# A change to a kernel

A Trainium2 kernel in raw Bass. Each change is traced through the code before it is run; then its result is given, and at the end why.

## The inputs

From the reference program:

~~~python
D_MODEL = 1024
BATCH = 1
SEQ = 256
DEPTH = 2
CHUNK = 64
HG_HEADS = 4
HG_DK = 128
HG_W = HG_HEADS * HG_DK
RET_HEADS = 4
RET_DK = 128
RET_DV = 256
RET_QK = RET_HEADS * RET_DK
RET_V = RET_HEADS * RET_DV
ML_HEADS = 4
ML_DK = 128
ML_DV = 256
ML_QK = ML_HEADS * ML_DK
ML_V = ML_HEADS * ML_DV
CONV_W = 4
D_FF = 4 * D_MODEL
EPS = 1e-6
GATE_CAP = 15.0
ROPE_BASE = 10000.0
N_EVEN = (DEPTH + 1) // 2
N_ODD = DEPTH // 2
EVEN_IN = 4 * HG_W + 2 * RET_QK + 2 * RET_V
EVEN_OUT = HG_W + RET_V
ODD_IN = 2 * ML_QK + 2 * ML_V + 2 * ML_HEADS
DEPTH_2 = 1
DN_HEADS = 4
DN_HEAD_DIM = 128
DN_WIDTH = DN_HEADS * DN_HEAD_DIM
DN_CONV = 4
DN_CHUNK = 64
MB_HEADS = 8
MB_HEAD_DIM = 64
MB_WIDTH = MB_HEADS * MB_HEAD_DIM
MB_BLOCK = 256
MB_TOPK = 3
MB_QCHUNK = 32
N_BRANCH = 2
IN_COLS = 4 * DN_WIDTH + 2 * DN_HEADS + 4 * MB_WIDTH + N_BRANCH * D_MODEL
NORM_EPS = 1e-6
_drawn_inputs = setup_inputs
def setup_inputs(seed=0):
    out = dict(first_inputs(seed))
    for name, value in second_inputs(seed + 1).items():
        if name != "x":
            out[name + "_2"] = value
    return out
def setup_inputs(seed=0):
    import zlib
    import numpy as np
    out = dict(_drawn_inputs(seed))
    spreads = {}
    factors = {'hg_lower_bound': 2.918,
     'od_conv_b': 7.428,
     'g_pre_2': 8.0,
     'g_post_2': 8.0,
     'a_log_2': 5.963,
     'dn_norm_g_2': 8.0}
    for name, (base, spread) in spreads.items():
        noise = np.random.default_rng([zlib.crc32(name.encode()), seed]).standard_normal(out[name].shape)
        drawn = base * np.exp(spread * noise) if base else spread * noise
        out[name] = jnp.asarray(drawn.astype(out[name].dtype))
    for name, factor in factors.items():
        out[name] = (out[name] * factor).astype(out[name].dtype)
    return out
~~~

## The kernel

This version passes the check below. Parts that the changes do not touch are left out, as marked.

~~~python
from contextlib import ExitStack
import numpy as np
import concourse.bass as bass
import concourse.mybir as mybir
from concourse.alu_op_type import AluOpType as ALU
F32 = mybir.dt.float32
F32R = mybir.dt.float32r
BF16 = mybir.dt.bfloat16
ACT = mybir.ActivationFunctionType
AX = mybir.AxisListType.X
P = 128
T = 256
TT = T // P
D = 1024
DC = D // P
EPS = 1e-6
# ... lines 17 to 157 left out
O_AT = dict(q=0, k=1024, v=2048, og=4096, w=6144, pt=7680, rows=9216, junk=13568, pre=15616, y=0)
# ... lines 159 to 169 left out
LEAD = dict(xs=8192, bias=4096, z=11264, r=17664)
GATE = dict(z=0, src=16, mag=24, e=32, q=40, q2=48, sp=56, sum=64, ealog=72)
GATE_ACC = dict(z=1536, sum=1568, m=1584, row=1664)
# ... lines 173 to 175 left out
def build(nc, weights, cols, rows, const, const_even, masks, x_in, out, stop=None):
    with ExitStack() as ctx:
        def sb(name, shape, dt=F32):
            return ctx.enter_context(nc.sbuf_tensor(name, shape, dt))
        def sem(name):
            return ctx.enter_context(nc.semaphore(name))
# ... lines 182 to 189 left out
        f_lo = sb("f_lo", [P, 2, 4, T], F32R)
        rowbuf = sb("rowbuf", [P, D])
        ada_acc = sb("ada_acc", [P, 2, 512])
        colbuf = sb("colbuf", [P, NCOL])
        cst = sb("cst", [P, C_W])
        msk = sb("msk", [P, P + 7 * 64 + 6 * 32], mybir.dt.uint16)
        stat = sb("stat", [P, 160])
        ada_col = sb("ada_col", [P, 16])
        gat = sb("gat", [P, 80])
        arena = sb("arena", [P, ARENA])
        lin = [ctx.enter_context(nc.psum_tensor(f"lin{i}", [P, 1024], F32)) for i in range(2)]
        acc = ctx.enter_context(nc.psum_tensor("acc", [P, 2048], F32))
        wg = h_hi[:, 8, 0:128].rearrange("p (k a m) -> p k a m", k=DC, a=2)
        wg_hi, wg_lo = wg[:, :, 0, :], wg[:, :, 1, :]
        def col(name, i=0, n=1, rows_=P):
            return colbuf[0:rows_, COL[name] + i:COL[name] + i + n]
        def const_of(name, rows_=P):
            return cst[0:rows_, C_AT[name][0]:C_AT[name][1]]
        ident, ones = const_of("ident"), const_of("ones")
        def gate_part(part):
            return part[:, 0, :, :].rearrange("p c t -> p (c t)")
        whole_ones = f_hi[:, 1, 0, 0:P]
        def gate(name, n=8):
            return gat[:, GATE[name]:GATE[name] + n]
        def level_mask(l):
            return msk[:, P + 64 * l:P + 64 * (l + 1)]
        def small_mask(l):
            at = P + 7 * 64 + 32 * l
            return msk[:, at:at + 32].rearrange("p (o t) -> p o t", o=1)
        def small_blocks(ap, r):
            return ap[32 * r:32 * r + 32, :].rearrange("p (n t) -> p n t", n=8)[:, :, 32 * r:32 * r + 32]
        def compact(ap, r):
            return ap[32 * r:32 * r + 32, :].rearrange("p (n t) -> p n t", n=8)
        def low(name, b, off=0):
            a = S_AT[name] + off
            return arena[64 * b:64 * b + 64, a:a + 512]
        def low_block(name, i, b, off=0):
            a = S_AT[name] + off + 64 * i
            return arena[64 * b:64 * b + 64, a:a + 64]
        def own_blocks(ap, b, at=None):
            c = 64 * b if at is None else at
            return ap[64 * b:64 * b + 64, :].rearrange("p (n t) -> p n t", n=8)[:, :, c:c + 64]
        def by_tile(ap):
            return ap.rearrange("p (t h) -> p t h", t=TT)
        def ev(name, n=1024, off=0):
            return arena[:, E_AT[name] + off:E_AT[name] + off + n]
        def ev_const(name):
            a, b = CE_AT[name]
            return arena[:, E_AT["even"] + a:E_AT["even"] + b]
        loaded = [sem(f"loaded{i}") for i in range(RAW)]
        x_loaded = [sem(f"x_loaded{i}") for i in range(TT)]
        first_loaded = sem("first_loaded")
        first_hi = sem("first_hi")
        first_lo = sem("first_lo")
        x_turned = sem("x_turned")
        x_r = sem("x_r")
        x_r_turned = sem("x_r_turned")
        z0_ready = sem("z0_ready")
        qs_ready = sem("qs_ready")
        turns_ready = sem("turns_ready")
        h_lo_done = sem("h_lo_done")
        warm_ready = sem("warm_ready")
        s_ident = sem("ident_loaded")
        s_small = sem("small_loaded")
        s_const = sem("const_loaded")
        s_even = sem("even_loaded")
        acc_done = sem("acc_done")
        s_row = sem("row_loaded")
        hi_done = sem("hi_done")
        tile_split = sem("tile_split")
        tile_used = sem("tile_used")
        lin_special = sem("lin_special")
        lin_free = [sem(f"lin_free{i}") for i in range(2)]
        act_step = sem("act_step")
        dve_step = sem("dve_step")
        ss_ready = sem("ss_ready")
        ms_ready = sem("ms_ready")
        sd_ready = sem("sd_ready")
        xn_ready = sem("xn_ready")
        ht_hi = sem("ht_hi")
# ... lines 270 to 275 stand in the diff
        ht_ready = sem("ht_ready")
        lead_done = sem("lead_done")
        z_out = sem("z_out")
        r_done = sem("r_done")
        rb_done = sem("rb_done")
        deg_done = sem("deg_done")
        deg_read = sem("deg_read")
        r_ready = sem("r_ready")
        tanh_done = sem("tanh_done")
        gates_done = sem("gates_done")
        gate_rows = sem("gate_rows")
        gates_summed = sem("gates_summed")
        gate_cast = sem("gate_cast")
        gate_split = sem("gate_split")
        z_gate = sem("z_gate")
        sp_ready = sem("sp_ready")
        cum_done = sem("cum_done")
        c_gate = sem("c_gate")
        crow_done = sem("crow_done")
        crow_ready = sem("crow_ready")
        wg_hi_ready = sem("wg_hi_ready")
        wg_ready = sem("wg_ready")
        abs_ready = sem("abs_ready")
        exp_ready = sem("exp_ready")
        rows_ready = sem("rows_ready")
        conv_ready = sem("conv_ready")
        taps_ready = sem("taps_ready")
        v_conv = sem("v_conv")
        silu_ready = sem("silu_ready")
        w_diff_ready = sem("w_diff_ready")
        w_exp_ready = sem("w_exp_ready")
        l2_sq = sem("l2_sq")
        l2_done = sem("l2_done")
        erow_ready = sem("erow_ready")
        kbg_ready = sem("kbg_ready")
        qg_ready = sem("qg_ready")
        at_ready = sem("at_ready")
        am_ready = sem("am_ready")
        zero_ready = sem("zero_ready")
        y_near = sem("y_near")
        p_done = sem("p_done")
        p_copied = sem("p_copied")
        lv_done = sem("lv_done")
        X_ready = sem("X_ready")
        Y_ready = sem("Y_ready")
        length_ready = sem("length_ready")
        norm_done = sem("norm_done")
        cols_done = sem("cols_done")
        cols_read = sem("cols_read")
        half_done = sem("half_done")
        turned_back = sem("turned_back")
        relu_ready = sem("relu_ready")
        cross_read = sem("cross_read")
        by_done = sem("by_done")
        by_read = sem("by_read")
        u_done = sem("u_done")
        v_ready = sem("v_ready")
        wt_ready = sem("wt_ready")
        s_done = sem("s_done")
        bs_done = sem("bs_done")
        bs_ready = sem("bs_ready")
        mx_ready = sem("mx_ready")
        be_ready = sem("be_ready")
        sig_ready = sem("sig_ready")
        mix_ready = sem("mix_ready")
        s_out = sem("s_out")
        f_gate_ready = sem("f_gate_ready")
        logf_ready = sem("logf_ready")
        diff_ready = sem("diff_ready")
        decay_ready = sem("decay_ready")
        z_ready = sem("z_ready")
        level_done = sem("level_done")
        level_free = sem("level_free")
        swap_ready = sem("swap_ready")
        rope_ready = sem("rope_ready")
        o_done = sem("o_done")
        o_used = sem("o_used")
        pt_ready = sem("pt_ready")
        sc_done = sem("sc_done")
        block = ctx.enter_context(nc.Block())
        def counter(eng):
            seen = {}
            def after(s, n=1):
                seen[s.name] = seen.get(s.name, 0) + n
                eng.wait_ge(s, seen[s.name])
# ... lines 361 to 376 left out
        def accumulated(eng, name, t, c):
            if t == 0 or c == 0:
                eng.wait_ge(acc_done, 3 * SUMS.index(name) + 2 * t + c + 1)
            else:
                eng.wait_ge(tile_used, ORDINAL[LAST[name]])
# ... lines 382 to 411 left out
        def _(pool):
# ... lines 413 to 415 left out
            for i in range({"even": 1, "mlp0": 2, "odd": 3, "mlp1": 4}.get(stop, 6)):
                if i == 5:
                    for o in range(1, 4):
# ... lines 419 to 421 left out
                        pool.tensor_tensor(v[:, :, o:T], v[:, :, o:T], tap[:, :, 0:T - o], ALU.add).then_inc(v_conv, 1)
# ... lines 423 to 435 left out
        def _(pe):
# ... lines 437 to 853 left out
            def row(i, base=O_AT["rows"]):
# ... lines 855 to 870 left out
            def to_columns(which, base, first=0):
                for i, w in enumerate(which):
                    for t in range(TT):
                        at = first + (i * TT + t) * H
                        mm = pe.transpose(acc[:, at:at + H], row(w, base)[:, t * P:(t + 1) * P], ident[0:H, 0:H])
# ... lines 876 to 886 left out
            turned_columns(GATE_ACC["row"], stat[:, 56:64]).then_inc(crow_done, 1)
            project_token_major("mv0", (1,))
            def maximum_columns():
                after(crow_ready)
                for t in range(TT):
                    at = GATE_ACC["m"] + t * H
                    mm = pe.transpose(acc[:, at:at + H], row(8)[:, t * P:(t + 1) * P], ident[0:H, 0:H])
# ... lines 894 to 934 left out
            def srow(i):
                return row(i, S_AT["rows"])
            def fill(name, half):
                (project_feature_major if name in ("dk", "dq", "dv", "bq", "bk") else project_token_major)(name, (half,))
            def sum_squares(src):
                after(l2_sq)
                for i in range(8):
                    for r in range(4):
                        mm = pe.matmul(acc[32 * r:32 * r + 32, i:i + 1], at(src, 32, i * P + 32 * r), ones[:, 0:1],
                                       start=True, stop=True)
                mm.then_inc(cols_done, 1)
# ... lines 946 to 957 left out
            def decay_turned():
                after(sp_ready)
                turned_columns(GATE_ACC["row"], gate("sum")).then_inc(crow_done, 1)
            last_lead()
            project_feature_major("dq", (0,), gates_turned)
            sum_squares("sqk")
# ... lines 964 to 970 left out
            def decay_rows():
# ... lines 972 to 976 left out
                sum_squares("sqq")
# ... lines 978 to 1123 left out
                            mm = pe.matmul(o, at("pt", 64, (3 * h + t + s) * P + 64 * b), at("bv", 64, s * 512 + h * 64),
                                           start=(s == 0), stop=(s == t))
            mm.then_inc(by_done, 1)
            fill("gm0", 1)
            fill("gm1", 0)
            after(o_used)
            transposes(["byt"], lambda c, t: at("ymb", P, t * 512 + c * P))
            late.clear()
            fill("gm1", 1)
            after(by_read)
            read_out(pe, "byt")
            def y_mix(c, t):
                return at("mix", P, t * D + c * P)
            def mixed_part(c):
                return f_hi[:, 0, c, :], f_lo[:, 0, c, :]
            for c in range(2):
                for n in range(2):
                    if c == 1 and n == 1:
                        after(mix_ready)
                        transposes(["y2a"], y_mix)
                    for t in range(TT):
                        mm = row_products(FIRST["mb_out"] + n, n, t, (c,), mixed_part, n == 0, n == 1,
                                          lambda t, c: c * 1024 + t * 512)
                    if c == 1:
                        mm.then_inc(tile_used, 1)
                if c == 0:
                    mm.then_inc(half_done, 1)
            for t in range(TT):
                for n in range(2):
                    mm = row_products(FIRST["out"] + n, n, t, range(2), chunk, n == 0, False)
                    if t == 1:
                        mm.then_inc(tile_used, 1)
                if t == 0:
                    after(mix_ready)
                    transposes(["y2b"], y_mix, 4)
            for t in range(TT):
                for c in range(2):
                    for n in range(2, 4):
                        mm = row_products(FIRST["out"] + n, n, t, (c,), chunk, False, n == 3)
                        if t == 1 and c == 1:
                            mm.then_inc(tile_used, 1)
                    if t == 0 or c == 0:
                        mm.then_inc(acc_done, 1)
        @block.scalar
        def _(act):
            after = counter(act)
            steps = [0]
            split_next = [0]
            def link(ins):
                steps[0] += 1
                ins.then_inc(act_step, 1)
                act.wait_ge(act_step, steps[0])
            def split_until(n):
                for j in range(split_next[0], min(n, n_tiles)):
                    if is_ada(j):
                        continue
                    o = ORDINAL[j]
                    act.wait_ge(loaded[j % RAW], 16 * (j // RAW + 1))
                    if o >= SPLIT:
                        act.wait_ge(tile_used, o - SPLIT + 1)
                    act.copy(w_hi[:, o % SPLIT, :], raw[:, j % RAW, :]).then_inc(hi_done, 1)
                split_next[0] = max(split_next[0], min(n, n_tiles))
            def ahead(name):
                split_until(past(name, 3))
            def root():
                after(ms_ready)
                s = root.width
                act.activation(stat[:, 32:32 + s], stat[:, 16:16 + s], ACT.Sqrt).then_inc(sd_ready, 1)
            def load_root():
                act.activation(stat[:, 159:160], ident[:, 0:1], ACT.Sqrt)
            def load_exp():
                act.activation(stat[:, 159:160], ident[:, 0:1], ACT.Exp)
            def tile_root(t):
                after(ms_ready)
                act.activation(stat[:, 32 + t:33 + t], stat[:, 16 + t:17 + t], ACT.Sqrt, scale=1.0 / D).then_inc(sd_ready, 1)
            def squares(src, t, c):
                at = 4096 + t * D + c * 512
                act.activation(arena[:, at:at + 512], src, ACT.Square, accum_out=stat[:, 2 * t + c:2 * t + c + 1]).then_inc(ss_ready, 1)
            def sum_squares(name, t, c):
                accumulated(act, name, t, c)
# ... lines 1204 to 1213 stand in the diff
                        after(x_done)
                        at = 4096 + t * D + c * 512
                        j = 4 + 2 * t + c
                        act.activation(arena[:, at:at + 512], x[:, t, c * 512:(c + 1) * 512], ACT.Square,
                                       accum_out=stat[:, j:j + 1]).then_inc(xx_ready, 1)
                def x_root(t):
                    after(ms_ready)
                    act.activation(stat[:, 34 + t:35 + t], stat[:, 18 + t:19 + t], ACT.Sqrt, scale=1.0 / D).then_inc(sd_ready, 1)
                def h_part(t, b):
                    after(xt_done)
                    for k in range(4 * b, 4 * b + 4):
                        src = pair(names[t])[:, k * P:(k + 1) * P]
                        if bias is None:
                            ins = act.activation(h_hi[:, k, t * P:(t + 1) * P], src, ACT.Identity, scale=gain(k), bias=0.0)
                        else:
                            at = LEAD["bias"] + t * D + k * P
                            ins = act.activation(arena[:, at:at + P], src, ACT.Identity, scale=gain(k), bias=bias(k))
                    ins.then_inc(ht_hi if bias is None or b == 0 else freed(names[t]), 1)
                split_until(past(name, 2) if bias is None else LAST[name])
                load_root()
                for c in range(2):
                    sum_squares(name, 0, c)
                tile_root(0)
                if bias is None:
                    sum_squares(name, 1, 0)
                    h_part(0, 0)
                    h_part(0, 1)
                    sum_squares(name, 1, 1)
                    tile_root(1)
                    h_part(1, 0)
                    h_part(1, 1)
                    split_until(past(name, 3))
                    for t in range(TT):
                        x_squares(t)
                        x_root(t)
                else:
                    x_squares(0)
                    x_root(0)
                    split_until(past(name, 1))
                    h_part(0, 0)
                    h_part(0, 1)
                    sum_squares(name, 1, 0)
                    split_until(past(name, 2))
                    sum_squares(name, 1, 1)
                    tile_root(1)
                    split_until(past(name, 3))
                    x_squares(1)
                    x_root(1)
                    split_until(past(name, 4))
                    h_part(1, 0)
                    h_part(1, 1)
            def lead_out(name, t, func, scaled=True):
                if t == 0:
                    after(lead_done)
                else:
                    act.wait_ge(tile_used, ORDINAL[LAST[name]])
                if scaled:
                    after(r_done)
                z = LEAD["z"] + t * 512
                act.activation(arena[:, z:z + 512], acc[:, t * 512:(t + 1) * 512], func,
                               scale=r_of(t) if scaled else 1.0).then_inc(z_out, 1)
            def gate_rows_out():
                after(gates_done)
                act.copy(arena[0:16, CROSS:CROSS + T], acc[0:16, 1536:1536 + T]).then_inc(gate_rows, 1)
            def all_partitions_out():
                after(rb_done)
                act.copy(arena[:, LEAD["r"]:LEAD["r"] + T], acc[:, 1024:1024 + T]).then_inc(r_ready, 1)
            def r_of(t):
                return stat[:, 10 + t:11 + t]
            def to_h(names, gain, bias=None, dst=h_hi, first=0):
                for i, name in enumerate(names):
                    filled(act, name)
                    for c in range(4):
                        k = first + 4 * i + c
                        ins = act.activation(dst[:, k, :], pair(name)[:, c * T:(c + 1) * T], ACT.Identity,
                                             scale=gain(k), bias=0.0 if bias is None else bias(k))
                        if c % 2 == 1:
                            ins.then_inc(ht_hi, 1)
            def head_squares(width, junk):
                for i in range(TT * H):
                    ins = act.activation(arena[:, junk + i * width:junk + (i + 1) * width], acc[:, i * width:(i + 1) * width], ACT.Square,
                                         accum_out=stat[:, i:i + 1])
                ins.then_inc(ss_ready, 1)
                root.width = TT * H
                root()
            def mlp(l):
# ... lines 1300 to 1303 left out
                for i in range(8):
# ... lines 1305 to 1320 left out
                    act.activation(f_hi[:, i % 2, :, :], r.rearrange("p (c t) -> p c t", c=4), ACT.Square).then_inc(f_hi_ready, 1)
# ... lines 1322 to 1326 left out
            act.activation(stat[:, 159:160], stat[:, 158:159], ACT.Sqrt)
            def first_high(ks):
                for k in ks:
                    if k % 2 == 0:
                        after(x_turned)
                    ins = act.activation(h_hi[:, k, :], acc[:, k * T:(k + 1) * T], ACT.Identity, scale=col("n0g", k), bias=0.0)
# ... lines 1333 to 1344 left out
            for t in range(TT):
                tile_root(t)
# ... lines 1347 to 1376 left out
            def scaled_out(name, dst, func=ACT.Copy):
                ahead(name)
                filled(act, name)
                for t in range(TT):
                    ins = act.activation(dst[:, t, :], pair(name)[:, t * 512:(t + 1) * 512], func, scale=r_of(t))
# ... lines 1382 to 1429 left out
            def row(i, base=O_AT["rows"]):
                return arena[0:H, base + i * T:base + (i + 1) * T]
            def conv_silu(dst, bias=None):
                after(conv_ready)
                silu(dst, bias)
            def silu(dst, bias=None):
                for b in range(4):
                    d = arena[:, dst + b * T:dst + (b + 1) * T]
                    ins = act.activation(d, d, ACT.Silu, bias=0.0 if bias is None else col(bias[0], bias[1] + b))
# ... lines 1439 to 1448 left out
            act.activation(gate("z", 16), gate("z", 16), ACT.Tanh, scale=1 / 15.0).then_inc(tanh_done, 1)
            copy_out("mq", arena[:, O_AT["pre"]:O_AT["pre"] + 1024])
            after(abs_ready)
            act.activation(gate("e"), gate("mag"), ACT.Exp, scale=-1.0).then_inc(exp_ready, 1)
# ... lines 1453 to 1466 left out
            act.activation(w, w, ACT.Exp, scale=-1.0).then_inc(w_exp_ready, 1)
# ... lines 1468 to 1484 left out
            def srow(i):
                return row(i, S_AT["rows"])
            def root_lengths():
                after(ms_ready)
                act.activation(stat[:, 32:40], stat[:, 16:24], ACT.Sqrt).then_inc(sd_ready, 1)
# ... lines 1490 to 1499 left out
            act.activation(at("sqk"), at("k"), ACT.Square).then_inc(l2_sq, 1)
            act.activation(gate("ealog", 4), col("alog", 0, 4), ACT.Exp)
            after(abs_ready)
            act.activation(gate("e"), gate("mag"), ACT.Exp, scale=-1.0).then_inc(exp_ready, 1)
# ... lines 1504 to 1513 left out
            act.activation(at("sqq"), at("q"), ACT.Square).then_inc(l2_sq, 1)
# ... lines 1515 to 1521 left out
            def taps(o):
                for b in range(4):
                    d = at("v", T, b * T) if o == 0 else at("pre", T, (o - 1) * 1024 + b * T)
                    ins = act.activation(d, at("pre", T, 2048 + b * T), ACT.Copy, scale=col("convd", (8 + b) * 4 + 3 - o))
# ... lines 1526 to 1542 left out
            for i in range(8):
                ins = act.activation(at("vb", P, i * P), pair("dvt")[:, i * P:(i + 1) * P], ACT.Copy, scale=stat[:, 128 + i:129 + i])
# ... lines 1545 to 1572 left out
            act.activation(at("wt", 512), acc[:, 512:1024], ACT.Copy, scale=-1.0).then_inc(wt_ready, 1)
# ... lines 1574 to 1582 left out
            for h in range(8):
                for t in range(TT):
                    s = at("s", P * (t + 1), h * 384 + t * P)
                    i = t * 8 + h
                    ins = act.activation(s, s, ACT.Exp, bias=stat[:, 16 + i:17 + i], accum_out=stat[:, 32 + i:33 + i])
# ... lines 1588 to 1600 left out
            load_root()
            last_residual("out")
            act.wait_ge(x_done, 4 * len(SUMS))
            act.dma_start(out[0, P:T, 512:D], x[:, 1, 512:D]).then_inc(s_out, 16)
        @block.vector
        def _(dve):
            after = counter(dve)
            steps = [0]
            split_next = [0]
            def link(ins):
                steps[0] += 1
                ins.then_inc(dve_step, 1)
                dve.wait_ge(dve_step, steps[0])
            def split_until(n):
                for j in range(split_next[0], min(n, n_tiles)):
                    r = raw[:, j % RAW, :]
                    if is_ada(j):
                        i, part = int(TILES[j][0][3:]), TILES[j][4] // 512
                        dve.wait_ge(loaded[j % RAW], 16 * (j // RAW + 1))
                        if i >= 2 and part == 0:
                            dve.wait_ge(lin_special, SPECIAL[f"ada{i - 2}"] + 1)
                        a = ada_acc[:, i % 2, :]
                        for k in range(4):
                            w = r[:, k * 512:(k + 1) * 512]
                            ck = stat[:, 48 + 4 * part + k:49 + 4 * part + k]
                            if part == 0 and k == 0:
                                link(dve.tensor_scalar(a, w, ck, None, ALU.mult))
                            elif k < 3:
                                link(dve.scalar_tensor_tensor(a, w, ck, a, ALU.mult, ALU.add))
                            else:
                                dve.scalar_tensor_tensor(a, w, ck, a, ALU.mult, ALU.add).then_inc(tile_split, 1)
                                dve.wait_ge(tile_split, j + 1)
                        continue
                    o = ORDINAL[j]
                    dve.wait_ge(hi_done, o + 1)
                    hi = w_hi[:, o % SPLIT, :]
                    dve.tensor_tensor(w_lo[:, j % RAW, :], r, hi.bitcast(F32), ALU.subtract).then_inc(tile_split, 1)
                split_next[0] = max(split_next[0], min(n, n_tiles))
            def ahead(name):
                split_until(past(name, 3))
            def root(n, width):
                after(ss_ready)
                dve.tensor_scalar(stat[:, 16:16 + n], stat[:, 0:n], 1.0 / width, EPS, ALU.mult, ALU.add).then_inc(ms_ready, 1)
                after(sd_ready)
                link(dve.reciprocal(stat[:, 0:n], stat[:, 32:32 + n]))
            def after_squares(t):
                after(ss_ready)
                dve.tensor_scalar(stat[:, 16 + t:17 + t], stat[:, 2 * t:2 * t + 1], stat[:, 2 * t + 1:2 * t + 2], EPS * D,
                                  ALU.add, ALU.add).then_inc(ms_ready, 1)
            def root_of(t):
                after(sd_ready)
                link(dve.reciprocal(stat[:, 8 + t:9 + t], stat[:, 32 + t:33 + t]))
            def tile_root(t, meanwhile=lambda: None):
                after_squares(t)
                meanwhile()
                root_of(t)
            def to_h(names, gain, bias=None, dst=(h_hi, h_lo), first=0):
                for i, name in enumerate(names):
                    for c in range(4):
                        if c % 2 == 0:
                            after(ht_hi)
                        k = first + 4 * i + c
                        src = pair(name)[:, c * T:(c + 1) * T]
                        hi = dst[0][:, k, :].bitcast(F32)
                        lo = dst[1][:, k, :]
                        if bias is None:
                            ins = dve.scalar_tensor_tensor(lo, src, gain(k), hi, ALU.mult, ALU.subtract)
                        else:
                            tmp = arena[:, 4096 + k * T:4096 + (k + 1) * T]
                            link(dve.tensor_scalar(tmp, src, gain(k), bias(k), ALU.mult, ALU.add))
                            ins = dve.tensor_tensor(lo, tmp, hi, ALU.subtract)
                    ins.then_inc(freed(name), 1)
            def gained(t, c):
                return arena[:, 6144 + t * D + c * 512:6144 + t * D + (c + 1) * 512]
            def row_gain(t, c, row):
                at = t * D + c * 512
                link(dve.tensor_tensor(gained(t, c), acc[:, at:at + 512], row[:, c * 512:(c + 1) * 512], ALU.mult))
            def updated(t):
                for c in range(2):
                    x_half = x[:, t, c * 512:(c + 1) * 512]
# ... lines 1681 to 1691 stand in the diff
                    after(xx_ready, 2)
                    dve.tensor_scalar(stat[:, 18 + t:19 + t], stat[:, 4 + 2 * t:5 + 2 * t], stat[:, 5 + 2 * t:6 + 2 * t], EPS * D,
                                      ALU.add, ALU.add).then_inc(ms_ready, 1)
                def x_scale(t):
                    after(sd_ready)
                    r = stat[:, 10 + t:11 + t]
                    dve.reciprocal(r, stat[:, 34 + t:35 + t]).then_inc(r_done, 1)
                    after(r_done)
                    if bias is not None:
                        at = LEAD["xs"] + t * D
                        dve.tensor_scalar(arena[:, at:at + D], x[:, t, :], r, None, ALU.mult).then_inc(xn_ready, 1)
                def h_part(t, b):
                    if bias is None or b == 0:
                        after(ht_hi)
                    else:
                        read_out(dve, names[t])
                    ks = range(4 * b, 4 * b + 4)
                    def of(part, k):
                        return part[:, k, t * P:(t + 1) * P]
                    def src(k):
                        return pair(names[t])[:, k * P:(k + 1) * P]
                    if bias is None:
                        for k in ks:
                            ins = dve.scalar_tensor_tensor(of(h_lo, k), src(k), gain(k), of(h_hi, k).bitcast(F32), ALU.mult, ALU.subtract)
                        ins.then_inc(ht_ready if b == 0 else freed(names[t]), 1)
                        return
                    at = LEAD["bias"] + t * D + 4 * b * P
                    whole = arena[:, at:at + 512].rearrange("p (k t) -> p k t", k=4)
                    hi, lo = (part[:, 4 * b:4 * b + 4, t * P:(t + 1) * P] for part in (h_hi, h_lo))
                    link(dve.tensor_copy(hi, whole))
                    dve.tensor_tensor(lo, whole, hi.bitcast(F32), ALU.subtract).then_inc(ht_ready, 1)
                split_until(past(name, 2) if bias is None else LAST[name])
                after(s_row, 16)
                after(ss_ready)
                row_gain(0, 0, row)
                tile_root(0, lambda: row_gain(0, 1, row))
                updated(0)
                if bias is None:
                    after(ss_ready)
                    row_gain(1, 0, row)
                    h_part(0, 0)
                    h_part(0, 1)
                    tile_root(1, lambda: row_gain(1, 1, row))
                    updated(1)
                    h_part(1, 0)
                    h_part(1, 1)
                    split_until(past(name, 3))
                    for t in range(TT):
                        x_mean(t)
                        x_scale(t)
                else:
                    x_mean(0)
                    x_scale(0)
                    split_until(past(name, 1))
                    h_part(0, 0)
                    h_part(0, 1)
                    after(ss_ready)
                    row_gain(1, 0, row)
                    split_until(past(name, 2))
                    tile_root(1, lambda: row_gain(1, 1, row))
                    updated(1)
                    split_until(past(name, 3))
                    x_mean(1)
                    x_scale(1)
                    split_until(past(name, 4))
                    h_part(1, 0)
                    h_part(1, 1)
            dve.memset(arena[:, WARM:WARM + 256], 0.0)
            dve.memset(stat[:, 158:159], 1.0).then_inc(warm_ready, 1)
            def first_low(c):
                w = slice(c * 1024, (c + 1) * 1024)
                return dve.tensor_tensor(w_lo[:, 0, w], raw[:, 0, w], w_hi[:, 0, w].bitcast(F32), ALU.subtract)
            def first_h_low(ks):
                for k in ks:
                    if k % 2 == 0:
                        after(ht_hi)
                    ins = dve.scalar_tensor_tensor(h_lo[:, k, :], acc[:, k * T:(k + 1) * T], col("n0g", k), h_hi[:, k, :].bitcast(F32),
                                                   ALU.mult, ALU.subtract)
                    if k % 2 == 1:
                        ins.then_inc(h_lo_done, 1)
# ... lines 1772 to 1791 left out
            for t in range(TT):
                after(ss_ready)
                after_squares(t)
            for t in range(TT):
                after(sd_ready)
# ... lines 1797 to 1801 left out
            def forget_bound():
                after(decay_ready)
                link(dve.tensor_tensor(stat[:, 84:88], stat[:, 72:76], stat[:, 76:80], ALU.add))
                link(dve.tensor_tensor(stat[:, 84:88], stat[:, 84:88], stat[:, 80:84], ALU.add))
                link(dve.reciprocal(stat[:, 84:88], stat[:, 84:88]))
                link(dve.tensor_tensor(stat[:, 84:88], stat[:, 72:76], stat[:, 84:88], ALU.mult))
                link(dve.tensor_scalar(stat[:, 60:64], stat[:, 84:88], -1.0, 1.0, ALU.mult, ALU.add))
# ... lines 1809 to 1818 left out
            for h in range(H):
                ins = dve.tensor_scalar(ev("Z0", T, h * T), ev("Z0", T, h * T), stat[:, 60 + h:61 + h], stat[:, 84 + h:85 + h],
                                        ALU.mult, ALU.add)
            ins.then_inc(f_gate_ready, 1)
            dve.wait_ge(f_gate_ready, 1)
            dve.tensor_scalar(ev("k"), ev("Z0"), -1.0, 1.0, ALU.mult, ALU.add).then_inc(z_ready, 1)
# ... lines 1825 to 1827 left out
            for h in range(H):
                ins = dve.tensor_tensor_scan(ev("b", T, h * T), const_of("reset"), ev("D", T, h * T), 0.0, ALU.mult, ALU.add)
            link(ins)
            def diffs(l):
# ... lines 1832 to 1848 left out
                else:
                    link(dve.tensor_tensor(d[:, :, 0, :], end(0), b[:, :, 0, :], ALU.subtract))
                    dve.tensor_tensor(d[:, :, 0, :], d[:, :, 0, :], end(1), ALU.add)
                    dve.tensor_tensor(d[:, :, 1, :], end(1), b[:, :, 1, :], ALU.subtract)
                    dve.tensor_copy(d[:, :, 2, :], b[:, :, 2, :])
                    ins = dve.tensor_tensor(d[:, :, 3, :], b[:, :, 3, :], end(2), ALU.add)
# ... lines 1855 to 1894 left out
            def rope(name, dst):
# ... lines 1896 to 1904 left out
                dve.tensor_tensor(ev(dst), ev(dst), swap, ALU.add).then_inc(rope_ready, 1)
# ... lines 1906 to 1972 left out
            def mlp(l):
                split_until(past(f"up{l}_0", 2) + 1)
                every = arena[:, LEAD["r"]:LEAD["r"] + T].rearrange("p (o t) -> p o t", o=1).to_broadcast([P, 4, T])
                for i in range(8):
# ... lines 1977 to 1981 left out
                    if i > 0:
                        at = 8192 + (i % 2) * 1024
                        for j in range(2):
                            after(cross_read)
                            ins = dve.tensor_tensor(arena[:, at + j * 512:at + (j + 1) * 512].rearrange("p (b t) -> p b t", b=2),
                                                    part_of_pair(f"{name}.{j}", 0), cross(j), ALU.add)
# ... lines 1988 to 2007 left out
            def ada_columns(i):
                filled(dve, f"ada{i}")
                p = pair(f"ada{i}")[:, 0:4]
                if i < 2:
                    dve.tensor_tensor(ada_col[:, 4 * i:4 * i + 4], p, col("bshift", 4 * i, 4), ALU.add).then_inc(freed(f"ada{i}"), 1)
                else:
                    j = 4 * (i - 2)
                    dst = ada_col[:, 8 + j:12 + j]
                    dve.tensor_tensor(dst, p, col("bscale", j, 4), ALU.add).then_inc(freed(f"ada{i}"), 1)
                    read_out(dve, f"ada{i}")
                    link(dve.tensor_scalar(dst, dst, 1.0, None, ALU.add))
# ... lines 2019 to 2023 left out
            def row(i, base=O_AT["rows"]):
                return arena[0:H, base + i * T:base + (i + 1) * T]
            def conv(name, pre, dst, weight, chunk, taps=4):
                read_out(dve, name)
                for j in reversed(range(taps)):
                    o = taps - 1 - j
                    for b in range(4):
# ... lines 2031 to 2035 left out
                        else:
                            ins = dve.scalar_tensor_tensor(d, src, w, d, ALU.mult, ALU.add)
# ... lines 2038 to 2040 left out
            def rest_of_log1p():
                q, q2, e, sp = (gate(n) for n in ("q", "q2", "e", "sp"))
                after(exp_ready)
                link(dve.tensor_scalar(q2, e, 2.0, None, ALU.add))
# ... lines 2045 to 2048 left out
                for i in range(7, 0, -1):
                    link(dve.scalar_tensor_tensor(sp, sp, 1.0 / (2 * i + 1), q2, ALU.add, ALU.mult))
                link(dve.scalar_tensor_tensor(sp, sp, 1.0, q, ALU.add, ALU.mult))
                link(dve.tensor_scalar(q2, gate("src"), 0.0, None, ALU.max))
                link(dve.scalar_tensor_tensor(sp, sp, 2.0, q2, ALU.mult, ALU.add))
# ... lines 2054 to 2057 left out
            link(dve.memset(row(5), 1.0))
            split_until(LAST["mq"] + 3)
            after(gates_summed)
            for t in range(TT):
                z = gate("z", 16)[:, 8 * t:8 * t + 8]
                ins = dve.scalar_tensor_tensor(z, z_acc[:, 8 * t:8 * t + 8], stat[:, 10 + t:11 + t], col("gateb", 0, 8), ALU.mult, ALU.add)
# ... lines 2064 to 2073 left out
            dve.scalar_tensor_tensor(by_tile(stat[:, 56:64]), th[:, :, 0:4], 15.0, by_tile(gate("sum")), ALU.mult, ALU.add).then_inc(c_gate, 1)
# ... lines 2075 to 2082 left out
            dve.tensor_tensor_scan(row(8), row(5), acc[0:H, GATE_ACC["row"]:GATE_ACC["row"] + T], 0.0, ALU.mult, ALU.max).then_inc(crow_ready, 1)
# ... lines 2084 to 2113 left out
            after(ss_ready)
            link(dve.tensor_tensor(stat[:, 16:24], stat[:, 0:8], stat[:, 80:88], ALU.mult))
            link(dve.tensor_tensor(stat[:, 16:24], stat[:, 16:24], stat[:, 80:88], ALU.mult))
            dve.tensor_scalar(stat[:, 16:24], stat[:, 16:24], 1.0 / 256, EPS, ALU.mult, ALU.add).then_inc(ms_ready, 1)
            after(sd_ready)
# ... lines 2119 to 2140 left out
            def srow(i):
                return row(i, S_AT["rows"])
# ... lines 2143 to 2146 left out
            bias = col("dtb", 0, 8).rearrange("p (o h) -> p o h", o=1).to_broadcast([P, TT, 8])
            dve.tensor_tensor(z16, by_tile(z_acc), bias, ALU.add).then_inc(z_gate, 1)
# ... lines 2149 to 2157 left out
            def lengths(reads, meanwhile=lambda: None):
                after(cols_done)
                dve.tensor_scalar(stat[:, 16:24], acc[:, 0:8], EPS, None, ALU.add).then_inc(cols_read, 1)
# ... lines 2161 to 2163 left out
                after(sd_ready)
                dve.reciprocal(stat[:, 0:8], stat[:, 32:40]).then_inc(length_ready, 1)
            def normalised(dst, scale):
                after(norm_done)
                dve.scalar_tensor_tensor(at(dst), at(dst), scale, acc[:, 1024:2048], ALU.mult, ALU.mult).then_inc(l2_done, 1)
            def decay_sums():
                after(crow_done)
                link(dve.tensor_tensor_scan(srow(7), const_of("reset", H), acc[0:H, GATE_ACC["row"]:GATE_ACC["row"] + T], 0.0,
                                            ALU.mult, ALU.add))
# ... lines 2173 to 2178 left out
                link(dve.tensor_tensor(whole[:, :, 1, :], g[:, :, 1, :], end(0), ALU.add))
# ... lines 2180 to 2198 left out
                        ins = dve.tensor_scalar(at("D", 64, c), pair("drow")[:, c:c + 64], stat[:, j:j + 1], 0.0, ALU.subtract, ALU.min)
# ... lines 2200 to 2272 left out
            dve.tensor_tensor(at("grow"), pair("gate")[:, :], rowbuf[:, :], ALU.add).then_inc(freed("gate"), 1)
# ... lines 2274 to 2279 left out
            for g in range(2):
                after(bs_done)
                dve.scalar_tensor_tensor(at("s", 1536, g * 1536).rearrange("p (h t) -> p h t", h=4), sc[:, :, 0:384], 64 ** -0.5,
                                         blk, ALU.mult, ALU.add).then_inc(bs_ready, 1)
# ... lines 2284 to 2290 left out
            def gated(i, gate):
# ... lines 2292 to 2296 left out
                else:
                    own = acc[:, i * 1024:(i + 1) * 1024].rearrange("p (t c) -> p t c", t=TT)
                    link(dve.tensor_tensor(sig, own, sig, ALU.mult))
                    dve.tensor_tensor(mix, mix, sig, ALU.add).then_inc(mix_ready, 1)
# ... lines 2301 to 2385 left out
~~~

## The check

Each version is built for the chip and then run in the instruction-level simulator with its race detector on. The run must end, and the outputs must be finite and agree with the reference within bounds. A version can fail by a data race, a semaphore race, a deadlock, NaN or inf, wrong values, a read of memory that it has not written, or a refusal by the build. The simulator fills memory that was never written with NaN and refuses most reads of bytes that still belong to an earlier tile.

## Change 1, to the kernel above

~~~diff
--- before.py
+++ after.py
@@ -270,6 +270,8 @@
         f_hi_ready = sem("f_hi_ready")
         f_ready = sem("f_ready")
         x_done = sem("x_done")
+        half_root = sem("half_root")
+        last_square = sem("last_square")
         c_ready = sem("c_ready")
         xt_done = sem("xt_done")
         xx_ready = sem("xx_ready")
@@ -1204,10 +1206,15 @@
                 squares(acc[:, t * D + c * 512:t * D + (c + 1) * 512], t, c)
             def last_residual(name):
                 split_until(LAST[name] + 2)
-                for t in range(TT):
-                    for c in range(2):
-                        sum_squares(name, t, c)
-                    tile_root(t)
+                for c in range(2):
+                    sum_squares(name, 0, c)
+                tile_root(0)
+                sum_squares(name, 1, 0)
+                accumulated(act, name, 1, 1)
+                act.activation(arena[:, 4096 + D + 512:4096 + 2 * D], acc[:, D + 512:2 * D], ACT.Square, accum_out=stat[:, 3:4])                    .then_inc(last_square, 1)
+                act.wait_ge(half_root, 1)
+                act.wait_ge(last_square, 1)
+                act.activation(stat[:, 33:34], stat[:, 3:4], ACT.Sqrt, scale=1.0 / D, bias=stat[:, 144:145]).then_inc(sd_ready, 1)
             def boundary(name, names, gain, bias=None):
                 def x_squares(t):
                     for c in range(2):
@@ -1681,11 +1688,17 @@
                     dve.scalar_tensor_tensor(x_half, gained(t, c), stat[:, 8 + t:9 + t], x_half, ALU.mult, ALU.add).then_inc(x_done, 1)
             def last_residual(name, row):
                 split_until(LAST[name] + 2)
-                for t in range(TT):
-                    after(ss_ready)
-                    row_gain(t, 0, row)
-                    tile_root(t, lambda: row_gain(t, 1, row))
-                    updated(t)
+                after(ss_ready)
+                row_gain(0, 0, row)
+                tile_root(0, lambda: row_gain(0, 1, row))
+                updated(0)
+                after(ss_ready)
+                dve.tensor_scalar(stat[:, 144:145], stat[:, 2:3], 1.0 / D, EPS, ALU.mult, ALU.add).then_inc(half_root, 1)
+                row_gain(1, 0, row)
+                dve.wait_ge(last_square, 1)
+                row_gain(1, 1, row)
+                root_of(1)
+                updated(1)
             def boundary(name, names, gain, bias=None):
                 row = rowbuf[:, :]
                 def x_mean(t):
~~~

### Trace

1. The diff, in order.
   - Hunk 1 adds two semaphores, `half_root` and `last_square`.
   - Hunk 2 unrolls ScalarE's `last_residual`. Tile 0 keeps its form and `sum_squares(name, 1, 0)` stays. The fourth square writes `arena[:, 5632:6144]` and `stat[:, 3:4]`, reads `acc[:, 1536:2048]`, and increments `last_square` instead of `ss_ready`. The final Sqrt reads `stat[:, 3:4]` with bias `stat[:, 144:145]`, writes `stat[:, 33:34]` and increments `sd_ready`.
   - Hunk 3 unrolls VectorE's `last_residual`. It writes `stat[:, 144:145]` from `stat[:, 2:3]`, increments `half_root`, waits on `last_square` before `row_gain(1, 1, row)`, and calls `root_of(1)` without `after_squares(1)`.

2. Semaphore budget. The Trainium skill's overview gives 256 hardware semaphores per core. The printed list holds roughly 120 to 130 names, plus `RAW` and a few pairs. Two more stay below the 256 on the core, of which some are reserved, unless `RAW` is enormous, and `raw` must fit in SBUF at 2048 fp32 per slot (8 KiB per partition), which bounds it under 28. This closes.

3. `ss_ready` in this function. ScalarE increments it at squares (0,0), (0,1) and (1,0): three times. VectorE consumes it at the first `after(ss_ready)`, inside `after_squares(0)`, and at the second `after(ss_ready)`: three times. Previously both counts were four. With base B the waits are B+1, B+2, B+3 and the increments reach B+3. The counts match.

4. `ms_ready`. VectorE increments once, in `after_squares(0)`. ScalarE's `tile_root(0)` does one `after(ms_ready)`. The second pair is removed on both sides, so nothing is left over. `sd_ready`: ScalarE increments in `tile_root(0)` and at the last Sqrt. VectorE calls `root_of(0)` and `root_of(1)`, each with one `after(sd_ready)`. Two against two.

5. Could the absolute waits `wait_ge(half_root, 1)` and `wait_ge(last_square, 1)` be met by an older call? They would be wrong on a second call of `last_residual`. ScalarE's printed call is `last_residual("out")`, just before the final output DMA. VectorE's call site is in left-out lines, but each VectorE call consumes counts that only the matching ScalarE call produces. Each semaphore gets one increment, so no different increment can meet its wait.

6. Is there a cycle? ScalarE reaches `half_root` after squares (0,0), (0,1), `tile_root(0)`, square (1,0), the PE wait and square (1,1).
   - VectorE needs the third `ss_ready` for `half_root`. ScalarE issues that before any wait on `half_root`.
   - Before it, VectorE needs `sd_ready` for tile 0, which ScalarE gives after `ms_ready`. VectorE increments `ms_ready` before `row_gain(0, 1)` and `root_of(0)`.
   - VectorE's `last_square` wait depends only on square (1,1), which waits only on PE through `accumulated`.
   - VectorE's last `sd_ready` wait comes after `half_root` has been incremented.
   The order is acyclic.

7. PE side. `accumulated(act, name, 1, 1)` takes the `else` arm, since t=1 and c=1, and waits on `tile_used` at `ORDINAL[LAST[name]]`. The old loop made this same call inside `sum_squares(name, 1, 1)`. The PE loop increments `tile_used` for n=3 only at t=1, c=1, on the closing matmul. The Trainium skill (TensorE) says matmuls complete in program order, so the group is complete at this wait.

8. PSUM collisions. `acc` is 2048 fp32, four banks of 512. The Trainium skill (PSUM) says that even two reads by different engines on one bank and quadrant collide.
   - Bank 0: VectorE reads after the first `ss_ready`, when ScalarE's square has completed.
   - Bank 1: VectorE reads after the second `ss_ready`.
   - Bank 2: `row_gain(1, 0)` follows the third `ss_ready`. ScalarE may then be reading bank 3, a different bank.
   - Bank 3: `row_gain(1, 1)` comes behind `dve.wait_ge(last_square, 1)`, which is attached to the ScalarE read itself. PE finished with bank 3 before that square began.
   No overlap on a bank remains.

9. The fourth square's addresses. The old form gives 4096 + 1·1024 + 1·512 = 5632 to 6144. The new slice is `4096 + D + 512` = 5632 to `4096 + 2*D` = 6144. The source was `acc[:, 1536:2048]` and still is. `accum_out` was `stat[:, 2*1+1]` = column 3, unchanged. `gained(0, 0)` begins at 6144, so the scratch touches no gained data.

10. The value. Formerly the mean input was s2 + s3 + EPS·D, and Sqrt scaled by 1/D gave sqrt((s2+s3)/D + EPS). Now column 144 holds s2/D + EPS through `ALU.mult, ALU.add`. ScalarE computes func(scale·in + bias) = sqrt(s3/D + s2/D + EPS). The result goes to column 33, which is what `root_of(1)` reads as `stat[:, 32 + t:33 + t]`, and it writes column 9, read by `updated(1)` as `8 + t`. The values agree up to rounding.

11. Same-engine hazard: the Sqrt reads column 3, the accumulator output of the preceding ScalarE instruction. The Trainium skill (VectorE) warns that a ScalarE accumulator output read by the next op is stale without a semaphore. `act.wait_ge(last_square, 1)` closes exactly that. The bias comes from VectorE, and `act.wait_ge(half_root, 1)` covers it. On VectorE the reciprocal in `root_of(1)` is linked before `updated(1)`, and `row_gain` is linked too.

12. Who else holds column 144? `stat` has 160 columns. Printed uses near it are 128 to 135 (the `vb` scales), 158 and 159. Left-out lines could use 144 earlier. Such a use would be harmful if another engine could still read or write it now. By this place VectorE has waited for ScalarE's third square, and that square waited for PE's `acc_done`, so earlier ScalarE and PE work lies behind the write. The new code needs the value only until the Sqrt.

13. Overwrites of old statistics. Column 3 is written after `tile_root(0)` has waited for VectorE's `ms_ready`, as before. Column 33 is written after `half_root`, which comes later in VectorE's order than the linked readers of earlier values. Column 2 is read by VectorE after its square completed, and no later printed instruction rewrites it.

14. Operand legality. A `[P, 1]` bias with an immediate scale has printed use in the Exp call with `bias=stat[:, 16 + i:17 + i]`. All new stat operands are fp32 in SBUF over 128 partitions. The VectorE instruction has one input and two immediates, as `root` has. `load_root()` precedes the call. The spaces before `.then_inc` on one line are valid Python.

15. Outputs. `updated(0)` and `updated(1)` still increment `x_done` four times, so `act.wait_ge(x_done, 4 * len(SUMS))` is met. `updated(1)` uses gained halves (1,0) and (1,1), both linked.

16. Weighing. The riskiest new access is VectorE's read of bank 3 in `row_gain(1, 1)`, closed by `dve.wait_ge(last_square, 1)`. Next is the Sqrt's read of column 3, closed by ScalarE's own wait. The only residue is an unseen use of column 144 or an unseen VectorE call site, and the printed ordering speaks against harm from either. The forecast is that the version passes.

Verdict before the run: it passes the check (chance of passing: 93 in 100).

### Result

The version passed the check.

## Why change 1 passed

A near version failed with a data race:

~~~text
PsumBankConflict: PSUM bank conflict (core 0): Activation READ(acc) and the earlier DVE READ(acc) both use PSUM bank 7, partitions 0-31, and nothing orders them: the earlier instruction is DVE instruction #799 and engine Activation is only synchronized with DVE instructions through #792.
Prior Instruction I-8890 : DVE TensorTensor wait:S[tile_used]>=138 out=[dt.float32@arena_set+7680:[[17920, 128], [1, 512]]] in=[dt.float32@acc_set+1536:[[2048, 128], [1, 512]], dt.float32@arena_set+15872:[[17920, 128], [1, 512]]] op=AluOpType.mult  update:S[dve_step]++1
[cut]
~~~

From that version to this one:

~~~diff
--- before.py
+++ after.py
@@ -1696,5 +1696,5 @@
                 dve.tensor_scalar(stat[:, 144:145], stat[:, 2:3], 1.0 / D, EPS, ALU.mult, ALU.add).then_inc(half_root, 1)
                 row_gain(1, 0, row)
-                accumulated(dve, name, 1, 1)
+                dve.wait_ge(last_square, 1)
                 row_gain(1, 1, row)
                 root_of(1)
~~~

The riskiest place is the last bank of `acc`, columns 1536 to 2047. ScalarE squares it while VectorE multiplies it in `row_gain(1, 1, row)`. The fourth square no longer increments `ss_ready`, so only `dve.wait_ge(last_square, 1)` holds VectorE back. That increment is attached to the square itself, so its read has completed when VectorE starts.

The near version had `accumulated(dve, name, 1, 1)` there. With t=1 and c=1 this waits on `tile_used`, shown in the message as `S[tile_used]>=138`. It proves that TensorE is finished and says nothing about ScalarE. Both engines could then read the bank together. The message names the multiply, with input `acc_set+1536` and output `arena_set+7680`, which is `gained(1, 1)`, against Activation's read of bank 7. The Trainium skill (PSUM) gives the rule: two engines on one bank and quadrant collide, read against read included.

The rest also holds. `ss_ready` has three increments and three waits, the `ms_ready` and `sd_ready` counts match, and sqrt(s3/D + (s2/D + EPS)) equals the old root up to rounding. ScalarE's own `act.wait_ge(last_square, 1)` guards its read of the accumulator output.

On a chip. No chip run of this version is shown, and a pass in the simulator leaves that open.

The trace in hindsight. The forecast was right. Step 8 decided it: it named the last bank, the read-read rule and the `last_square` wait, and step 7 kept TensorE's completion separate. Step 2 is false in its count: "The printed list holds roughly 120 to 130 names". Before the change there are 113 single semaphores, 34 up to `xx_ready` and 79 from `ht_ready`; `x_loaded` and `lin_free` add four, giving 117 plus `RAW`. With the two new ones it is 119 plus `RAW`, still below the 256 on the core, of which some are reserved, under that step's own bound on `RAW`. Steps 5, 12 and 16 leaned on left-out lines for VectorE's call site and for column 144; the pass settles both in the simulator.

To carry over. When a change splits a shared PSUM read's signal off onto a new semaphore, check that the other engine's read of the same bank waits for that reader's completion. A wait on the matmul that filled the bank does not order two readers.
